# A change to a kernel

A Trainium2 kernel in raw Bass. Each change is traced through the code before it is run; then its result is given, and at the end why.

## The inputs

From the reference program:

~~~python
D_MODEL = 1024
BATCH = 1
SEQ = 256
DEPTH = 2
MLA_HEADS = 8
MLA_Q_RANK = 256
MLA_KV_RANK = 128
MLA_NOPE = 64
MLA_ROPE = 32
MLA_V = 64
MOBA_HEADS = 8
MOBA_HEAD_DIM = 64
MOBA_BLOCK = 256
MOBA_TOPK = 3
MOBA_Q_CHUNK = 32
RET_HEADS = 4
RET_QK_DIM = 64
RET_V_DIM = 128
RET_CHUNK = 128
RET_THETA = 10000.0
ROPE_THETA = 500000.0
PARTIAL_ROPE_DIV = 4
ATTN_Q_BLOCK = 128
D_FF = 4 * D_MODEL
NORM_EPS = 1e-6
GN_EPS = 1e-5
NEG_INF = -1e30
MOBA_W = MOBA_HEADS * MOBA_HEAD_DIM
RET_QK_W = RET_HEADS * RET_QK_DIM
RET_V_W = RET_HEADS * RET_V_DIM
MLA_OUT_W = MLA_HEADS * MLA_V
IN_SPLIT_SIZES = (MLA_Q_RANK, MLA_KV_RANK, MLA_ROPE,
                  MOBA_W, MOBA_W, MOBA_W,
                  RET_QK_W, RET_QK_W, RET_V_W, RET_V_W,
                  D_MODEL, D_MODEL, D_MODEL)
IN_COLS = sum(IN_SPLIT_SIZES)
IN_SPLIT_IDX = tuple(int(i) for i in np.cumsum(IN_SPLIT_SIZES)[:-1])
GRID_W = 64
PLE_DIM = 256
EPS = 1e-6
GLA_HEADS = 4
GLA_DK = 128
GLA_DV = 256
def setup_inputs(seed=0):
    out = dict(first_inputs(seed))
    for name, value in second_inputs(seed + 1).items():
        if name != "x":
            out[name + "_2"] = value
    return out
def setup_inputs(seed=0):
    import zlib
    import numpy as np
    out = dict(_drawn_inputs(seed))
    spreads = {}
    factors = {'mla_q_norm': 8.0,
     'mla_kv_norm': 5.047,
     'ret_gn_w': 3.911,
     'ret_gn_b': 3.734,
     'g_q_norm_2': 8.0,
     'g_k_norm_2': 8.0}
    for name, (base, spread) in spreads.items():
        noise = np.random.default_rng([zlib.crc32(name.encode()), seed]).standard_normal(out[name].shape)
        drawn = base * np.exp(spread * noise) if base else spread * noise
        out[name] = __import__('jax').numpy.asarray(drawn.astype(out[name].dtype))
    for name, factor in factors.items():
        out[name] = (out[name] * factor).astype(out[name].dtype)
    return out
~~~

## The kernel

This version passes the check below. Parts that the changes do not touch are left out, as marked.

~~~python
from contextlib import ExitStack
import numpy as np
import concourse.bass as bass
from concourse import mybir
F32 = mybir.dt.float32
F32R = mybir.dt.float32r
ALU = mybir.AluOpType
ACT = mybir.ActivationFunctionType
AX = mybir.AxisListType
P = 128
TOK = 256
NT = TOK // P
# ... lines 13 to 25 left out
GLA_H, GLA_K, GLA_V, GLA_R, GLA_CHUNK = 4, 128, 256, 16, 64
# ... lines 27 to 79 left out
RING = 4
# ... lines 81 to 84 left out
    def __init__(self, ln, name, weight, tag, k_tiles, col, n, to=0):
        self.ln, self.name, self.weight, self.tag, self.k_tiles = ln, name, weight, tag, k_tiles
        self.col, self.n, self.to = col, n, to
# ... lines 88 to 107 left out
    up = [Chunk(ln, "up", "w_mlp_up", "f", KD, c, COLS, 4 * (c // COLS)) for c in range(0, D_FF, COLS)]
# ... lines 109 to 131 left out
SIGNALS = {
# ... lines 133 to 185 left out
    'low_by_dve'          : [552, 0, 0],
# ... lines 187 to 192 left out
class Plan:
    def __init__(self):
        self.unit, self.base, self.size = [], [], []
        for ln in range(BLOCKS):
            made = units_first(ln) if ln < LAYERS else units_second(ln)
            self.base.append(len(self.unit))
            self.size.append(len(made))
            self.unit += made
        self.n = len(self.unit)
        assert self.n % RING == 0
        self.chunks, uses = [], [0, 0]
        for u, (c, j) in enumerate(self.unit):
            if c not in self.chunks:
                c.first = u
                c.pair = 1 - self.unit[u - 1][0].pair if u else 0
# ... lines 208 to 213 left out
        self.early = {self.base[-1] + i: i for i in range(RING)}
        self.low, made = [], {"low_by_pool": 0, "low_by_dve": 0}
        for c, j in self.unit:
            by = "low_by_pool" if c.name == "up" and c.to >= 8 else "low_by_dve"
            made[by] += 1
            self.low.append((by, made[by]))
    def by_rows(self, c, j):
        return j < 2 and c.ln >= LAYERS and (c.tag in ("f", "g") or c.tag == "x" and c.ln > LAYERS)
    def part(self, ring, u, early=None):
        c = self.unit[u][0]
        tiles, slot = (early, self.early[u]) if early is not None and u in self.early else (ring, u % RING)
        return tiles[:, slot, 0:min(2, c.k_tiles), 0:c.n]
    def before(self, u):
        return u - 2 * RING if u - RING in self.early else u - RING
    def chunk(self, ln, name, to):
        return next(c for c in self.chunks if c.ln == ln and c.name == name and c.to == to)
class Stream:
    def __init__(self, plan, unit, follow):
        self.plan, self.unit, self.follow, self.u, self.ln = plan, unit, follow, 0, 0
    def to(self, n):
        while self.u < self.plan.base[self.ln] + n:
            self.unit(self.u)
            for delay, step in self.follow:
                c = self.plan.ends.get(self.u - delay)
                if c is not None:
                    step(c)
            self.u += 1
# ... lines 241 to 244 left out
        self.ln = ln
class Counts:
    def __init__(self, sems, sent):
        self.sems, self.sent, self.seen, self.own = sems, sent, {}, {}
    def at(self, name, value):
        assert value > 0, (name, value)
        return self.sems[name], value
    def dma(self, name, n):
        return self.at(name, 16 * n)
    def next(self, name, n=1):
        self.skip(name, n)
        return self.at(name, self.seen[name])
    def skip(self, name, n):
        self.seen[name] = self.seen.get(name, 0) + n
    def up(self, name, count=1):
# ... lines 260 to 266 stand in the diff
    return ap.unsqueeze(axis).broadcast_to(shape[:axis] + [count] + shape[axis:])
HALVES = [[(g, t) for t in range(NT)] for g in range(2)]
class Banks:
    def __init__(self):
        self.given, self.uses, self.turn = {}, [0] * 4, 0
    def get(self, key, among=(0, 1, 2, 3)):
        if key not in self.given:
            b = among[self.turn % len(among)]
            self.turn += 1
            self.given[key] = (b, self.uses[b])
            self.uses[b] += 1
        return self.given[key]
# ... lines 279 to 283 left out
def x_gain(ln):
    return 8 * ln if ln < LAYERS else 32 + 8 * (ln - LAYERS)
# ... lines 286 to 289 left out
def build(nc, io, totals, sent):
    ctx = ExitStack()
    with ctx:
        def sb(name, shape, dt=F32):
            return ctx.enter_context(nc.sbuf_tensor(name, shape, dt))
        sb("edge", [P, (nc.sbuf_base + 31) // 32 * -32 % LINE // 4])
        raw = sb("raw", [P, RING, 2, COLS])
        hi = sb("hi", [P, RING, 2, COLS], F32R)
        lo = sb("lo", [P, RING, 2, COLS], F32R)
# ... lines 299 to 310 left out
        hT = [nc.alloc_sbuf_tensor_at(f"hT{i}", [P, 32, TOK], F32R, offset=big + n * 32 * TOK * 4)
              for n, i in enumerate("hl")]
# ... lines 313 to 316 left out
        def at(name, kib, shape, dt=F32, base=arena):
            return nc.alloc_sbuf_tensor_at(name, shape, dt, offset=base + int(kib * 1024))
# ... lines 319 to 341 left out
        hi_early = at("hi_early", 32, [P, RING, 2, COLS], F32R, base=big)
        lo_early = at("lo_early", 48, [P, RING, 2, COLS], F32R, base=big)
        acc = ctx.enter_context(nc.psum_tensor("acc", [P, 4, COLS], F32))
        mix = ctx.enter_context(nc.psum_tensor("mix", [P, 4, COLS], F32))
# ... lines 346 to 351 left out
        def stationary(tag, k):
            if tag in ("x", "m", "f", "g") or (tag, k // 4) in (("gla", 1), ("attn", 0)):
                return [a[:, k, :] for a in xT]
            if tag == "h":
                return [a[:, k, :] for a in hT]
            if tag == "moba":
                return [a[:, k, :] for a in mobaT]
            if tag == "ret":
                return [a[:, k, :] for a in retT]
            at_k = {"lat": k, "kv": 2, "mla": k, "pe": k, "gla": k, "attn": k - 4}[tag]
            return [a[:, at_k, :] for a in oT]
        ident = cst("ident")
        sems = {name: ctx.enter_context(nc.semaphore(name)) for name in [*totals, *ONCE]}
        L = Layout()
        L.acc, L.attn, L.attnT, L.banks, L.const, L.cst, L.gains = acc, attn, attnT, Banks(), const, cst, gains
        L.hi, L.ident, L.kT, L.kd, L.km, L.ks, L.lo = hi, ident, kT, kd, km, ks, lo
        L.mix, L.params, L.pe_rows, L.plan, L.prob, L.probT, L.proj = mix, params, pe_rows, Plan(), prob, probT, proj
        L.qT, L.qd, L.raT, L.raw, L.seenT, L.sems, L.small = qT, qd, raT, raw, seenT, sems, small
        L.soft, L.states, L.tmp, L.vm, L.x, L.y = soft, states, tmp, vm, x, y
        L.junk, L.gain_rows, L.gain_cols, L.embed, L.ple_gate, L.stationary = junk, gain_rows, gain_cols, embed, ple_gate, stationary
        L.ra_rows = ra_rows
        L.gated, L.xT = gated, xT
        L.hi_early, L.lo_early = hi_early, lo_early
        block = ctx.enter_context(nc.Block())
        @block.tensor
        def _(pe):
            tensor_program(nc, pe, Counts(sems, sent), L)
        @block.sync
        def _(sp):
            sync_program(nc, sp, Counts(sems, sent), L, io)
        @block.gpsimd
        def _(pool):
            gpsimd_program(nc, pool, Counts(sems, sent), L)
        @block.scalar
        def _(act):
            scalar_program(nc, act, Counts(sems, sent), L, io)
        @block.vector
        def _(dve):
            vector_program(nc, dve, Counts(sems, sent), L)
KV_BANKS = (((0, 0), (0, 2)), ((0, 1), (1, 3)), ((1, 2),), ((1, 1),))
PLAIN_TURNS, DECAY_UNITS = 12, (3, 5)
INTER_PAIRS = (((0, 1), (1, 0)), ((2, 0), (1, 1)), ((2, 1), (3, 0)))
MLA_START, BEHIND_TURNS = 20, 1
MLA_UNITS = [1, 2, 2, 1, 2, 1, 1, 2, 1, 0]
# ... lines 396 to 401 stand in the diff
    def fill(key, products, among=(0, 1, 2, 3)):
        b, use = L.banks.get((ln, *key), among)
        if use:
            pe.wait_ge(*n.at(f"bank{b}_drained", use))
# ... lines 406 to 414 stand in the diff
                for t in range(NT):
                    yield nc.tensor.transpose(L.mix[0:width, b, i * TOK + t * P:i * TOK + (t + 1) * P], rows(t, k), L.ident)
        fill(key, products, among)
    def turn_half(tag, g, rows, among=(0, 1, 2, 3)):
        for j in (2 * g, 2 * g + 1):
            turn((tag, j), rows, (2 * j, 2 * j + 1), among=among)
    x_tile = lambda t, k: L.x[:, t, k * P:(k + 1) * P]
    y_tile = lambda t, k: L.y[:, t, k * P:(k + 1) * P]
    def products(u, rows, tiles=(0, 1)):
        c, j = L.plan.unit[u]
        hi, lo = L.plan.part(L.hi, u, L.hi_early), L.plan.part(L.lo, u, L.lo_early)
# ... lines 426 to 430 left out
        for t in rows:
            key = (c.ln, "lat", 1) if c.tag == "kv" else (c.ln, c.tag, "rows", t, j) if L.plan.by_rows(c, j) else (c.ln, c.tag, j)
            if key not in turned:
                turned.add(key)
                emptied(key[1:])
        pe.wait_ge(*n.at("hi_ready", u + 1))
        pe.wait_ge(*n.at(*L.plan.low[u]))
        for part in tiles[:c.k_tiles]:
            k = 2 * j + part
            ah, al = L.stationary(c.tag, k)
            for t in rows:
                out = L.acc[:, 2 * c.pair + t, 0:c.n]
                for a, w in ((ah, hi), (ah, lo), (al, hi)):
                    last = nc.tensor.matmul(out, a[:, t * P:(t + 1) * P], w[:, part, :],
# ... lines 445 to 452 stand in the diff
            last = products(u, (0,))
            begun.add(u)
            if L.plan.unit[u][0].final == u:
                last.then_inc(*n.up("rows0_done"))
    def turn_rows(tag, t, rows):
        for j in range(2):
# ... lines 459 to 464 left out
    def scores_of_two(tag, h, product):
        two = [L.banks.get((ln, tag, "s", g), (0, 1, 2)) for g in (h, h + 1)]
        for b, use in two:
            if use:
                pe.wait_ge(*n.at(f"bank{b}_drained", use))
        for i in range(2):
            for g, (b, use) in zip((h, h + 1), two):
                last = product(b, g, i)
                if i:
                    last.then_inc(*n.up(f"bank{b}_filled"))
    def prob_turn(tag, h):
        pe.wait_ge(*n.next("prob_scaled"))
        def products(b):
            for i, c in enumerate((TOK, 0, P)):
                yield nc.tensor.transpose(L.mix[:, b, i * P:(i + 1) * P], L.prob[:, h % 2, c:c + P], L.ident)
        fill((tag, "t", h), products, (0, 1, 2))
    def context_of_two(tag, h, v):
        j, i = h // 4, h // 2 % 2
        b, use = L.banks.get((ln, tag, j), (3,))
        if i == 0 and use:
            pe.wait_ge(*n.at(f"bank{b}_drained", use))
# ... lines 486 to 490 left out
        if i == 1:
            last.then_inc(*n.up(f"bank{b}_filled"))
    def context(tag, h, v, dv, blocks, per):
        g, i = h // per, h % per
        b, use = L.banks.get((ln, tag, "o", g), (3,))
        if i == 0 and use:
            pe.wait_ge(*n.at(f"bank{b}_drained", use))
# ... lines 498 to 502 left out
        if i == per - 1:
            last.then_inc(*n.up(f"bank{b}_filled"))
# ... lines 505 to 526 left out
    def first_layer():
# ... lines 528 to 530 left out
        if ln == 0:
            s.to(6)
            pe.wait_ge(L.sems["gain_rows_loaded"], 16 * (len(GAIN_ROWS) - 1))
# ... lines 534 to 606 left out
    def second_layer():
# ... lines 608 to 628 left out
        pe.wait_ge(*n.dma("walpha_loaded", 8 * (ln - LAYERS + 1)))
# ... lines 630 to 648 left out
        def gla_head(h):
# ... lines 650 to 656 left out
            for first in (0, 2):
                two = [L.banks.get((ln, "gla", "kv", h, i)) for i in (first, first + 1)]
                for b, use in two:
                    pe.wait_ge(*n.at(f"bank{b}_drained", use))
                for m in range(len(KV_BANKS[first])):
                    for (b, use), pairs in zip(two, KV_BANKS[first:first + 2]):
# ... lines 663 to 665 left out
                        if m == len(pairs) - 1:
                            last.then_inc(*n.up(f"bank{b}_filled"))
# ... lines 668 to 694 left out
        for h in range(AQ_H + 2):
# ... lines 696 to 704 left out
            if h >= 2:
                g, i, kv = (h - 2) // 2, h % 2, (h - 2) // (AQ_H // AKV_H)
                b, use = L.banks.get((ln, "gqa", "o", g), (3,))
                emptied(("gqa", "t", h - 2))
                if i == 0 and use:
                    pe.wait_ge(*n.at(f"bank{b}_drained", use))
# ... lines 711 to 714 left out
                if i == 1:
                    last.then_inc(*n.up(f"bank{b}_filled"))
# ... lines 717 to 742 left out
        pe.wait_ge(*n.dma("pe_rows_loaded", ln - LAYERS + 1))
# ... lines 744 to 759 left out
        if ln + 1 < BLOCKS:
# ... lines 761 to 766 left out
            halved.add(s.u)
        s.to(160)
    def rest_of_rows(tag, u):
        first_rows(u + (3 if tag == "x" else 2))
        pe.wait_ge(*n.next("x_rows"))
        turn_rows(tag, 1, x_tile)
        first_rows(u + 4)
# ... lines 774 to 779 stand in the diff
    s = Stream(L.plan, unit, [(TURN, hidden_turn)])
    pe.wait_ge(L.sems["x0_loaded"], 16)
    turn(("x", 0), x_tile, (0, 1))
    pe.wait_ge(L.sems["x0_rest_loaded"], 16)
    turn(("x", 1), x_tile, (2, 3))
    n.skip("x_rows", NT)
    for ln in range(BLOCKS):
        s.enter(ln)
        if ln == LAYERS:
            pe.wait_ge(L.sems["const_loaded"], 32)
# ... lines 790 to 793 left out
def sync_program(nc, sp, n, L, io):
    def unit(u):
        c, j = L.plan.unit[u]
        slot = u % RING
        if u >= RING:
            sp.wait_ge(*n.at(*L.plan.low[u - RING]))
        w = io[c.weight][c.ln % LAYERS]
        if c.k_tiles == 1:
            src, dst = w[:, c.col:c.col + c.n], L.raw[:, slot, 0, 0:c.n]
        else:
            src = w[2 * j * P:(2 * j + 2) * P, c.col:c.col + c.n].rearrange("(k p) n -> p k n", p=P)
            dst = L.raw[:, slot, :, 0:c.n]
        sem, _ = n.up(f"raw{slot}_loaded")
        sp.dma_start(dst, src).then_inc(sem, 16)
    def gain(slot, row):
        if f"gain{slot}_loaded" in n.own:
            sp.wait_ge(*n.at(f"gain{slot}_free", n.own[f"gain{slot}_loaded"]))
        sem, _ = n.up(f"gain{slot}_loaded")
        sp.dma_start(L.gains[:, slot], row.partition_broadcast(P)).then_inc(sem, 16)
    def narrow(parts):
# ... lines 814 to 816 left out
        for row in parts:
            sem, _ = n.up("params_loaded")
            sp.dma_start(L.params[:, col:col + row.shape[-1]], row.partition_broadcast(P)).then_inc(sem, 16)
            col += row.shape[-1]
    s = Stream(L.plan, unit, [])
    for c, sem, units in ((slice(0, 256), "x0_loaded", 1), (slice(256, COLS), "x0_rest_loaded", 2), (slice(COLS, D), "x1_loaded", 4)):
        sp.dma_start(L.x[:, :, c], io["x"][0].rearrange("(t p) d -> p t d", p=P)[:, :, c]).then_inc(L.sems[sem], 16)
# ... lines 824 to 834 stand in the diff
        s.to(140)
    for ln in range(LAYERS, BLOCKS):
        layer = ln - LAYERS
        s.enter(ln)
        s.to(4)
        narrow([io["g_q_norm_2"][layer], io["g_k_norm_2"][layer]])
        sp.wait_ge(*n.at("tmp_free", layer + 1))
# ... lines 842 to 845 left out
        gain(0, io["g_mix_post_2"][layer])
        gain(2, io["g_ple_post_2"][layer])
        gain(1, io["g_ffn_post_2"][layer])
# ... lines 849 to 855 left out
    for t in range(NT):
        for g in range(2):
            sp.wait_ge(*n.next("x_rows"))
            c = slice(g * COLS, (g + 1) * COLS)
            sp.dma_start(out[:, t, c], L.x[:, t, c]).then_inc(L.sems["stored"], 16)
    sp.wait_ge(L.sems["stored"], 16 * 2 * NT)
X_ROWS_BEFORE_LAST = 4 * (1 + 2 * LAYERS + 3 * LAYERS - 1)
def gpsimd_program(nc, pool, n, L):
    for u in range(L.plan.n):
        if L.plan.low[u][0] == "low_by_pool":
            slot = u % RING
            pool.wait_ge(*n.dma(f"raw{slot}_loaded", u // RING + 1))
            pool.wait_ge(*n.at("hi_ready", u + 1))
            nc.gpsimd.tensor_tensor(L.lo[:, slot], L.raw[:, slot], L.hi[:, slot].bitcast(F32), ALU.subtract).then_inc(*n.up("low_by_pool"))
LOWS_AHEAD = 2
PLE_ROOT = -1024 / 27
def gain_col(L, tag, gain, k):
    at = gain + (k % 2 if tag == "gla" else k)
    return L.gain_cols[:, at:at + 1]
VAR, ROOT, NEWTON, MAXIMUM, SHIFT, SUMS, INVERSE, STATS, MOMENTS, PARTS, UNREAD = 0, 32, 64, 96, 100, 104, 120, 136, 184, 200, 204
LASTS = 136
PRE, PRE_F, VAR_X, POST, LATENT, VAR_L, PARTS_2, FINAL, SUM_2 = 208, 210, 212, 214, 216, 220, 224, 228, 230
Q_SCALE, VAR_G, ROOT_G = 232, 248, 136
NEWTON_2 = 256
HALVES_AHEAD = 3
def scalar_program(nc, act, n, L, io):
    ln = 0
    def high(u):
        slot = u % RING
        act.wait_ge(*n.dma(f"raw{slot}_loaded", u // RING + 1))
        if u in L.plan.early:
            out = next(c for c in L.plan.chunks if c.ln == BLOCKS - 2 and c.weight == "w_ffn_out_2" and c.to == COLS)
            act.wait_ge(*n.at("unit_used", out.final + 1))
        elif u >= RING:
            act.wait_ge(*n.at("unit_used", L.plan.before(u) + 1))
        nc.scalar.activation(L.plan.part(L.hi, u, L.hi_early), L.plan.part(L.raw, u), ACT.Copy).then_inc(*n.up("hi_ready"))
    def highs(end):
        for u in range(n.own.get("hi_ready", 0), min(end, L.plan.n)):
            high(u)
    def unit(u):
        highs(u + HALVES_AHEAD + 1)
    def filled(key):
        b, use = L.banks.get((ln, *key))
        act.wait_ge(*n.at(f"bank{b}_filled", use + 1))
        return b
    def empty(key, dst, width, rows=P):
        b = filled(key)
        nc.scalar.activation(dst, L.mix[0:rows, b, 0:width], ACT.Copy).then_inc(*n.up(f"bank{b}_drained"))
    def split(tag, j, tiles=2, gain=None, to=None):
        b = filled((tag, j))
        for i in range(tiles):
            dst = L.stationary(to or tag, 2 * j + i)[0]
            scale = 1.0 if gain is None else gain_col(L, tag, gain, 2 * j + i)
            last = nc.scalar.activation(dst, L.mix[:, b, i * TOK:(i + 1) * TOK], ACT.Copy if gain is None else ACT.Identity, scale=scale)
        last.then_inc(*n.up("half_ready"))
    def split_half(tag, g, gain=None):
        for j in (2 * g, 2 * g + 1):
            split(tag, j, gain=gain)
    def split_rows(tag, t, gain=None):
        for j in range(2):
# ... lines 916 to 918 left out
            else:
                for i in range(2):
                    last = nc.scalar.activation(L.xT[0][:, 2 * j + i, t * P:(t + 1) * P], L.mix[:, b, i * P:(i + 1) * P], ACT.Identity,
                                                scale=gain_col(L, tag, gain, 2 * j + i))
            last.then_inc(*n.up("half_ready"))
# ... lines 924 to 926 left out
    def square_of(c, t):
        if t == 0:
            act.wait_ge(*n.next("rows0_done"))
        else:
            act.wait_ge(*n.at("unit_used", c.final + 1))
        square(pair(c)[:, t], PARTS + c.to // COLS * 2 + t)
    def gated(c, t):
        if t == 0:
            act.wait_ge(*n.next("rows0_done"))
        else:
            act.wait_ge(*n.at("unit_used", c.final + 1))
# ... lines 938 to 944 left out
    def square(src, at, of=D):
# ... lines 946 to 949 left out
    def squares(rows, g, ready="x_rows", parts=PARTS):
        for t in range(NT):
            act.wait_ge(*n.next(ready))
            square(rows[:, t, g * COLS:(g + 1) * COLS], parts + 2 * g + t)
    def softmax_exp(tag, h, scale):
        act.wait_ge(*n.next("shift_ready"))
        g, i, s = h // 4, h % 4, h % 2
        for t, c, w in ((1, 0, TOK), (0, TOK, P)):
            p = L.prob[:, s, c:c + w]
            last = nc.scalar.activation(p, p, ACT.Exp, bias=L.small[:, SHIFT + 2 * s + 1 - t:SHIFT + 2 * s + 2 - t], scale=scale,
                                 accum_out=L.small[:, SUMS + 8 * g + 4 * t + i:SUMS + 8 * g + 4 * t + i + 1])
        last.then_inc(*n.up("prob_ready"))
    def softmax_heads(tag, heads, scale, units):
        for h in range(heads + 2):
            if h < heads:
                softmax_exp(tag, h, scale)
            if h == 6:
                split(tag, 0)
# ... lines 968 to 970 left out
    def pair(c):
        return L.acc[:, 2 * c.pair:2 * c.pair + 2, :]
    def after(c):
        if c.name == "gate" or c.name == "silu" and ln < LAYERS or c.name == "head":
            act.wait_ge(*n.at("unit_used", c.final + 1))
            for t in range(NT):
                last = nc.scalar.activation(L.proj[:, t, c.to:c.to + c.n], pair(c)[:, t, 0:c.n],
                                            ACT.Sigmoid if c.name == "gate" and ln < LAYERS and G_MOBA <= c.to < G_RET else ACT.Identity,
                                            scale=L.small[:, PRE + t:PRE + t + 1])
            last.then_inc(*n.up(f"pair{c.pair}_drained"))
        elif c.name == "q_up":
            act.wait_ge(*n.at("unit_used", c.final + 1))
            for t in range(NT):
                last = nc.scalar.activation(L.y[:, t, c.to:c.to + c.n], pair(c)[:, t, 0:c.n], ACT.Identity, scale=L.small[:, LATENT + t:LATENT + t + 1])
            last.then_inc(*n.up(f"pair{c.pair}_drained"))
        elif c.name == "kv_up":
            act.wait_ge(*n.at("unit_used", c.final + 1))
            for rows, cols in ((L.km[:, :, :, 0:NOPE], slice(0, NOPE)), (L.vm, slice(NOPE, NOPE + MLA_V))):
                for t in range(NT):
                    src = pair(c)[:, t].rearrange("p (h d) -> p h d", h=4)[:, :, cols]
                    last = nc.scalar.activation(rows[:, t, c.to:c.to + 4, :], src, ACT.Identity, scale=L.small[:, LATENT + NT + t:LATENT + NT + t + 1])
            last.then_inc(*n.up(f"pair{c.pair}_drained"))
        elif c.name == "silu":
            act.wait_ge(*n.at("unit_used", c.final + 1))
            for t in range(NT):
                last = nc.scalar.activation(L.proj[:, t, c.to:c.to + COLS], pair(c)[:, t], ACT.Silu, scale=L.small[:, PRE + t:PRE + t + 1])
            last.then_inc(*n.up(f"pair{c.pair}_drained"))
        elif c.name == "glu_gate":
            if c.to == 0:
                act.wait_ge(*n.next("scale_ready"))
            act.wait_ge(*n.at("unit_used", c.final + 1))
            slot = c.to // 4 % 2
            for t in range(NT):
                last = nc.scalar.activation(L.y[:, t, slot * COLS:slot * COLS + c.n], pair(c)[:, t, 0:c.n], ACT.Silu,
                                            scale=L.small[:, PRE_F + t:PRE_F + t + 1])
            last.then_inc(*n.up(f"pair{c.pair}_drained"))
        elif c.name == "normed" and c.weight == "w_ffn_out_2" and c.to == 0:
            act.wait_ge(*n.at("unit_used", c.final + 1))
            for t in range(NT):
                square(pair(c)[:, t], PARTS + t)
    def embedded(c):
        act.wait_ge(*n.at("unit_used", c.final + 1))
        nc.scalar.activation(L.embed[:, :, c.to:c.to + COLS], pair(c), ACT.Copy).then_inc(*n.up(f"pair{c.pair}_drained"))
# ... lines 1014 to 1022 left out
    def hidden(c):
        if c.name == "up" or c.name == "glu_up":
            for j in range(c.to // 2, (c.to + c.n // P) // 2):
                split("h", j)
    def open_next(final=False):
        nonlocal ln
        ln += 1
        split_half("x", 0, x_gain(ln))
        ln -= 1
        squares(L.x, 0)
        if final:
# ... lines 1034 to 1042 stand in the diff
        split("lat", 0, gain=72 + 2 * ln)
        split("lat", 1, 1, gain=76 + ln - 2)
        s.to(MLA_START)
        for j in range(4):
            empty(("mla", "q", j), L.qT[0:QK_D, 2 * j:2 * j + 2, :], 2 * TOK, QK_D)
        s.on(BEHIND_TURNS)
        softmax_heads("mla", MLA_H, QK_D ** -0.5, MLA_UNITS)
        empty(("ret", "q", 0), L.qT[:, 0:2, :], 2 * TOK)
        split("mla", 1)
# ... lines 1052 to 1056 left out
        split("moba", 1)
        if ln == LAYERS - 1:
            act.wait_ge(*n.at("consts_used", 1))
            act.dma_start(L.const[:, P:CONST_COLS[1]], io["const_second"][:, P:]).then_inc(L.sems["const_loaded"], 16)
# ... lines 1061 to 1067 left out
        split_half("ret", 0)
        s.to(66)
        split_half("m", 0)
        s.to(70)
        split_half("m", 1)
        s.to(75)
        split_half("f", 0, f_gain(ln))
        squares(L.x, 0)
        s.to(77)
        squares(L.x, 1)
        s.to(78)
        split_half("f", 1, f_gain(ln))
# ... lines 1080 to 1082 left out
    def second_layer():
        nonlocal ln
        if ln == LAYERS:
            s.to(1)
            squares(L.x, 1)
            s.to(2)
            split_half("x", 1, x_gain(ln))
            squares(L.x, 1, "scaled_rows", PARTS_2)
        else:
            s.to(1)
            split_rows("x", 1, x_gain(ln))
            squares(L.x, 0)
            s.to(2)
            split_half("x", 1, x_gain(ln))
            squares(L.x, 1)
# ... lines 1098 to 1103 left out
        for d in range(2):
            for t in range(NT):
                b = filled(("gla", "z", d, t))
                nc.scalar.activation(L.soft[d][:, t, :], L.mix[:, b, :], ACT.Abs).then_inc(*n.up("magnitude"))
            act.wait_ge(*n.next("magnitude", NT))
            nc.scalar.activation(L.soft[d][:, :, :], L.soft[d][:, :, :], ACT.Exp, scale=-1.0).then_inc(*n.up("logarithm"))
# ... lines 1110 to 1114 left out
        for d in range(2):
            if d:
                act.wait_ge(*n.next("decayed"))
            for j in range(2):
                b = filled(("gla", "cum", d, j))
                nc.scalar.activation(L.qd[:, 2 * j:2 * j + 2, :], L.mix[:, b, :], ACT.Exp)
                nc.scalar.activation(L.kd[:, 2 * j:2 * j + 2, :], L.mix[:, b, :], ACT.Exp, scale=-1.0)
                nc.scalar.activation(L.small[:, LASTS + 16 * d + 8 * j:LASTS + 16 * d + 8 * j + 8],
                                     L.mix[:, b, (0 if d else GLA_CHUNK - 1):2 * TOK:GLA_CHUNK], ACT.Exp).then_inc(*n.up(f"bank{b}_drained"))
            for t in range(NT):
                b = filled(("gla", "rest", d, t))
                nc.scalar.activation(L.ks[:, d, t, :], L.mix[:, b, :], ACT.Exp).then_inc(*n.up(f"bank{b}_drained"))
# ... lines 1127 to 1140 left out
        for var, _, r in keys:
# ... lines 1142 to 1144 left out
        for _, inv, r in keys:
            nc.scalar.activation(r, r, ACT.Identity, scale=L.small[:, inv:inv + 1]).then_inc(*n.up("keys_scaled"))
# ... lines 1147 to 1150 left out
        for h in range(AQ_H + 2):
            if h < AQ_H:
                act.wait_ge(*n.next("shift_ready"))
                b, use = L.banks.get((ln, "gqa", "s", h))
                for t in range(NT):
                    last = nc.scalar.activation(L.attn[:, h % 2, t, :], L.mix[:, b, t * TOK:(t + 1) * TOK], ACT.Exp,
                                                bias=L.small[:, SHIFT + 2 * (h % 2) + t:SHIFT + 2 * (h % 2) + t + 1],
                                                scale=L.small[:, Q_SCALE + 2 * h + t:Q_SCALE + 2 * h + t + 1],
                                                accum_out=L.small[:, SUMS + 4 * (h // 2) + 2 * t + h % 2:SUMS + 4 * (h // 2) + 2 * t + h % 2 + 1])
                last.then_inc(*n.up(f"bank{b}_drained"))
# ... lines 1161 to 1168 left out
            else:
# ... lines 1170 to 1174 left out
                if h in (2, 5):
                    split_half("gla", h // 3, gla_gain(ln))
# ... lines 1177 to 1180 left out
        split_half("attn", 1)
# ... lines 1182 to 1184 left out
        split_half("m", 0)
        s.to(74)
        split_half("m", 1)
        s.to(76)
        split("pe", 0)
# ... lines 1190 to 1206 left out
        squares(L.x, 0)
        s.to(83)
        split_half("f", 1, f_gain(ln))
        squares(L.x, 1)
# ... lines 1211 to 1225 left out
        split_half("g", 1)
# ... lines 1227 to 1245 left out
        if ln + 1 < BLOCKS:
            ln += 1
            split_rows("x", 0, x_gain(ln))
            ln -= 1
            gated(b, 1)
            s.to(160)
            gated_square(a, 1)
        else:
            gated(b, 1)
# ... lines 1255 to 1260 stand in the diff
    act.dma_start(L.gain_rows[row:row + rows, :], gain_source(io, name)).then_inc(L.sems["attn_gain_loaded"], 16)
    act.wait_ge(L.sems["junk_clear"], 1)
# ... lines 1263 to 1274 stand in the diff
        first_layer() if ln < LAYERS else second_layer()
def vector_program(nc, dve, n, L):
    v = nc.vector
    ln = 0
    mix, small, proj, y, x = L.mix, L.small, L.proj, L.y, L.x
    def col(at, w=1):
# ... lines 1281 to 1286 left out
    def low(u):
        if u < L.plan.n and L.plan.low[u][0] == "low_by_dve":
            slot = u % RING
            dve.wait_ge(*n.dma(f"raw{slot}_loaded", u // RING + 1))
            dve.wait_ge(*n.at("hi_ready", u + 1))
            raw, hi, lo = L.plan.part(L.raw, u), L.plan.part(L.hi, u, L.hi_early), L.plan.part(L.lo, u, L.lo_early)
            v.tensor_tensor(lo, raw, hi.bitcast(F32), ALU.subtract).then_inc(*n.up("low_by_dve"))
    lows_made = 2
    def lows(end):
        nonlocal lows_made
        for u in range(lows_made, min(end, L.plan.n)):
            low(u)
        lows_made = max(lows_made, end)
    def unit(u):
        lows(u + LOWS_AHEAD + 1)
    def filled(key):
        b, use = L.banks.get((ln, *key))
        dve.wait_ge(*n.at(f"bank{b}_filled", use + 1))
        return b
    def drain(ins, key):
        b, use = L.banks.get((ln, *key))
        ins.then_inc(*n.up(f"bank{b}_drained"))
        dve.wait_ge(*n.at(f"bank{b}_drained", use + 1))
    def empty(key, dst, width, rows=P):
        b = filled(key)
        drain(v.tensor_copy(dst, mix[0:rows, b, 0:width]), key)
    def split(tag, j, tiles=2, gain=None):
        b, use = L.banks.get((ln, tag, j))
        dve.wait_ge(*n.next("half_ready"))
        for i in range(tiles):
            hi, lo = L.stationary(tag, 2 * j + i)
            src = mix[:, b, i * TOK:(i + 1) * TOK]
            if gain is None:
                last = v.tensor_tensor(lo, src, hi.bitcast(F32), ALU.subtract)
            else:
                last = v.scalar_tensor_tensor(out=lo, in0=src, scalar=gain_col(L, tag, gain, 2 * j + i),
                                              in1=hi.bitcast(F32), op0=ALU.mult, op1=ALU.subtract)
        last.then_inc(*n.up(f"bank{b}_drained"))
    def split_half(tag, g, gain=None):
        for j in (2 * g, 2 * g + 1):
            split(tag, j, gain=gain)
    def split_rows(tag, t, gain=None):
        for j in range(2):
            b, use = L.banks.get((ln, tag, "rows", t, j))
            dve.wait_ge(*n.next("half_ready"))
            if gain is None:
                hi, lo = (a[:, 2 * j:2 * j + 2, t * P:(t + 1) * P] for a in L.xT)
                last = v.tensor_tensor(lo, mix[:, b, 0:TOK].rearrange("p (k c) -> p k c", k=2), hi.bitcast(F32), ALU.subtract)
            else:
                for i in range(2):
                    hi, lo = (a[:, 2 * j + i, t * P:(t + 1) * P] for a in L.xT)
                    last = v.scalar_tensor_tensor(out=lo, in0=mix[:, b, i * P:(i + 1) * P], scalar=gain_col(L, tag, gain, 2 * j + i),
                                                  in1=hi.bitcast(F32), op0=ALU.mult, op1=ALU.subtract)
            last.then_inc(*n.up(f"bank{b}_drained"))
    def inverse_root(var, out, width, halfway=None):
        r, va, a = col(out, width), col(var, width), col(NEWTON, width)
        b = col(NEWTON_2, width)
        link(v.tensor_scalar(r.bitcast(I32), va.bitcast(I32), -0.5, 0x5F3759DF, ALU.mult, ALU.add))
        link(v.tensor_tensor(a, r, r, ALU.mult))
        link(v.scalar_tensor_tensor(out=a, in0=a, scalar=0.375 ** 0.5, in1=va, op0=ALU.mult, op1=ALU.mult))
        link(v.scalar_tensor_tensor(out=b, in0=a, scalar=-10 / 3 * 0.375 ** 0.5, in1=a, op0=ALU.add, op1=ALU.mult))
        link(v.scalar_tensor_tensor(out=r, in0=b, scalar=1.875, in1=r, op0=ALU.add, op1=ALU.mult))
# ... lines 1349 to 1372 left out
    def norm_of_rows(out):
        dve.wait_ge(*n.next("squared", 2 * NT))
        mean_of_parts()
        inverse_root(VAR_X, out, NT)
    def gain_landed(slot):
        dve.wait_ge(*n.dma(f"gain{slot}_loaded", n.own.get(f"gain{slot}_free", 0) + 1))
# ... lines 1379 to 1381 left out
    def add_row(t):
        v.scalar_tensor_tensor(out=x[:, t, :], in0=y[:, t, :], scalar=col(POST + t), in1=x[:, t, :], op0=ALU.mult, op1=ALU.add).then_inc(*n.up("x_rows", 2))
# ... lines 1384 to 1418 left out
    def softmax_shift(tag, h, scale):
# ... lines 1420 to 1422 left out
        key = (tag, "s", h)
        b = filled(key)
        for i, c, w in ((0, 0, TOK), (1, TOK, P)):
            last = v.tensor_tensor_reduce(out=L.prob[:, s, c:c + w], in0=mix[:, b, c:c + w], in1=L.cst("causal")[:, c:c + w],
                                   scale=1.0, scalar=-3e38, op0=ALU.add, op1=ALU.max, accum_out=col(MAXIMUM + 2 * s + i))
        drain(last, key)
        v.tensor_scalar(col(SHIFT + 2 * s, 2), col(MAXIMUM + 2 * s, 2), -scale, None, ALU.mult).then_inc(*n.up("shift_ready"))
# ... lines 1430 to 1449 left out
    def drained(ins, c):
        name = f"pair{c.pair}_drained"
        ins.then_inc(*n.up(name))
        dve.wait_ge(*n.at(name, c.turn + 1))
    def scaled(dst, c, scale, of=lambda a: a):
# ... lines 1455 to 1457 left out
    def read_out(c):
        if c.name in ("gate", "head", "plain", "ple", "q_up", "kv_up", "silu", "glu_gate") or c.name == "normed" and (c.weight == "w_out_2" or c.to):
            return
        dve.wait_ge(*n.at("unit_used", c.final + 1))
        if c.name == "ra":
            two = lambda a: a[:, 0:2 * GLA_R].rearrange("p (d r) -> p d r", d=2)
            scaled(lambda t: L.ra_rows[:, t, :].rearrange("p (d t r) -> p d t r", d=2, t=NT)[:, :, t, 0:GLA_R], c, PRE, two)
            drained(scaled(lambda t: proj[:, t, c.to:c.to + BESIDE_RA], c, PRE, lambda a: a[:, 2 * GLA_R:]), c)
        elif c.name == "p":
            drained(scaled(lambda t: proj[:, t, c.to:c.to + c.n], c, PRE), c)
        elif c.name.startswith("branch"):
# ... lines 1469 to 1475 left out
            drained(v.tensor_tensor(proj[:, :, g:g + COLS], proj[:, :, g:g + COLS], pair(c), ALU.mult), c)
            if c.name not in ("branch_mla", "branch_gla"):
                into = (G_MLA if ln < LAYERS else at2(G_A)) + c.to
                m = proj[:, :, into:into + COLS]
                link(v.tensor_tensor(m, m, proj[:, :, g:g + COLS], ALU.add))
            if c.name in ("branch_moba", "branch_attn"):
                tell("rows_ready")
        elif c.name == "residual":
            for t in range(NT):
                r = x[:, t, c.to:c.to + COLS]
                link(v.tensor_tensor(r, r, pair(c)[:, t], ALU.add), "x_rows")
# ... lines 1487 to 1493 left out
        elif c.name == "up":
# ... lines 1495 to 1497 left out
            drained(last, c)
            r = y[:, :, slot * COLS:(slot + 1) * COLS]
            v.tensor_tensor(r, r, r, ALU.mult).then_inc(*n.up("rows_ready"))
        elif c.name == "glu_up":
# ... lines 1502 to 1507 left out
            drained(last, c)
            tell("rows_ready")
    def hidden(c):
        if c.name == "up" or c.name == "glu_up":
            for j in range(c.to // 2, (c.to + c.n // P) // 2):
                split("h", j)
    def retention_out(step):
        o = y[:, :, COLS:2 * COLS]
        oh = [(t, h, y[:, t, COLS + h * RET_V:COLS + (h + 1) * RET_V]) for t in range(NT) for h in range(RET_H)]
        if step == 0:
            for i, (t, h, r) in enumerate(oh):
                last = v.bn_stats(col(STATS + 6 * i, 6), r)
            link(last)
        elif step == 1:
# ... lines 1522 to 1524 left out
            link(v.tensor_scalar(col(VAR, 8), small[:, MOMENTS + 1:MOMENTS + 16:2], GN_EPS, None, ALU.add))
            inverse_root(VAR, ROOT, 8)
        elif step == 2:
            for i, (t, h, r) in enumerate(oh):
                last = v.tensor_scalar(r, r, col(MOMENTS + 2 * i), col(ROOT + i), ALU.subtract, ALU.mult)
# ... lines 1530 to 1532 left out
        elif step == 4:
            link(v.tensor_tensor(o, o, spread(L.params[:, COLS:2 * COLS], 1, NT), ALU.add))
# ... lines 1535 to 1546 left out
    def open_next(final=False):
        nonlocal ln
        ln += 1
        split_half("x", 0, x_gain(ln))
        ln -= 1
        if final:
            gain_landed(2)
# ... lines 1554 to 1562 stand in the diff
            drain(v.tensor_copy(L.gain_cols[:, first:N_GAIN_ROWS], mix[:, b, first:N_GAIN_ROWS]), ("gain_cols", 1))
            link(v.tensor_tensor(L.gain_cols[:, 32:40], L.gain_cols[:, 32:40], L.gain_cols[:, 64:72], ALU.mult))
            dve.sem_inc(L.sems["gain_cols_ready"], 1)
        tell("rows_ready")
        if ln == 0:
            dve.wait_ge(L.sems["const_loaded"], 16)
        for i, (a, w) in enumerate(((CQ, MLA_Q), (CKV, MLA_KV))):
# ... lines 1570 to 1575 left out
        split("lat", 0, gain=72 + 2 * ln)
        split("lat", 1, 1, gain=76 + ln - 2)
# ... lines 1578 to 1600 left out
        split("mla", 1)
        for h in range(RET_H + 1):
            if h < RET_H:
                key = ("ret", "s", h)
                b = filled(key)
# ... lines 1606 to 1609 left out
            if h in (2, 4):
                g = h // 2 - 1
                key = ("ret", "o", g)
                b = filled(key)
# ... lines 1614 to 1619 left out
        split("moba", 1)
        dve.wait_ge(*n.dma("params_loaded", 2 * (ln + 1)))
        for step, u in enumerate(RET_OUT):
# ... lines 1623 to 1625 left out
        split_half("ret", 0)
        s.to(66)
        split_half("m", 0)
        s.to(70)
        split_half("m", 1)
        s.to(75)
        split_half("f", 0, f_gain(ln))
        s.to(77)
        norm_of_rows(PRE_F)
        s.to(78)
        split_half("f", 1, f_gain(ln))
# ... lines 1637 to 1639 left out
    def gla_states(h):
        for d in range(2):
            for i in range(3):
# ... lines 1643 to 1650 left out
                else:
                    ins = v.scalar_tensor_tensor(out=L.states[:, d, i, :], in0=L.states[:, d, i - 1, :],
# ... lines 1653 to 1659 left out
        at = GLA_V + 512 * kind
# ... lines 1661 to 1665 left out
        for out, table, gain in zip(turns(kind), (c, sn, c, sn), (first, first, second, second)):
# ... lines 1667 to 1688 left out
    def gla_roots():
        link(v.tensor_scalar(col(VAR_G, 8), col(VAR_G, 8), NORM_EPS, None, ALU.add))
        inverse_root(VAR_G, ROOT_G, 8)
        b, use = L.banks.get((ln, "gla", "o", GLA_H - 1))
        dve.wait_ge(*n.at(f"bank{b}_drained", use + 1))
# ... lines 1694 to 1722 left out
    def second_layer():
# ... lines 1724 to 1770 left out
        for j in range(2):
            b, use = L.banks.get((ln, "gla", "q", j))
            dve.wait_ge(*n.at(f"bank{b}_drained", use + 1))
        for d in range(2):
            s.on(1)
            heads = slice(GLA_H * d, GLA_H * (d + 1))
            b, use = L.banks.get((ln, "gla", "cum", d, 1))
            dve.wait_ge(*n.at(f"bank{b}_drained", use + 1))
# ... lines 1779 to 1781 left out
            for t in range(NT):
                b, use = L.banks.get((ln, "gla", "rest", d, t))
                dve.wait_ge(*n.at(f"bank{b}_drained", use + 1))
            link(v.tensor_tensor(L.ks[:, d], L.ks[:, d], proj[:, :, GK:GK + COLS], ALU.mult))
            s.on(DECAY_UNITS[d] - 2)
        for h in range(GLA_H):
# ... lines 1788 to 1798 left out
            if h == 0:
                dve.wait_ge(*n.dma("params_loaded", 2 * LAYERS + 2 * (ln - LAYERS + 1)))
# ... lines 1801 to 1900 left out
        split_half("f", 1, f_gain(ln))
        s.to(86)
        norm_of_rows(PRE_F)
# ... lines 1904 to 1927 left out
        split_half("g", 1)
# ... lines 1929 to 1945 left out
        if ln + 1 < BLOCKS:
# ... lines 1947 to 1951 left out
            split_rows("x", 0, x_gain(ln))
# ... lines 1953 to 1956 left out
        else:
# ... lines 1958 to 1961 left out
            gated(b, 1)
            tell(f"pair{b.pair}_drained")
            gated_with_gain(b, 1)
            tell("gain2_free")
            dve.wait_ge(*n.next("squared", 2))
            mean_of_rows(1)
            inverse_root_of_rows(1)
# ... lines 1969 to 1980 stand in the diff
    tell("x_rows", 2 * NT)
    s = Stream(L.plan, unit, [(EVAC, read_out), (TURN, hidden)])
    for ln in range(BLOCKS):
        s.enter(ln)
        first_layer() if ln < LAYERS else second_layer()
INPUTS = ['x', 'attn_norm', 'w_in', 'mla_q_norm', 'mla_kv_norm', 'mla_w_q_up', 'mla_w_kv_up', 'ret_gn_w', 'ret_gn_b',
 'w_branch_mla', 'w_branch_moba', 'w_branch_ret', 'w_out', 'mlp_norm', 'w_mlp_up', 'w_mlp_down', 'final_norm',
# ... lines 1988 to 2003 left out
~~~

## The check

Each version is built for the chip and then run in the instruction-level simulator with its race detector on. The run must end, and the outputs must be finite and agree with the reference within bounds. A version can fail by a data race, a semaphore race, a deadlock, NaN or inf, wrong values, a read of memory that it has not written, or a refusal by the build. The simulator fills memory that was never written with NaN and refuses most reads of bytes that still belong to an earlier tile. The race detector takes semaphore waits and drains, with what follows from them, as order. Queue order serves between TensorE's matmuls and transposes, except in the row-tile case below; on another engine it does not order a compute instruction's write after an earlier compute instruction's read, whatever the distance. It also counts as data races, when nothing orders them, two engines on one PSUM bank and 32-partition quadrant, reads included; two matmuls from different row tiles of one tiling mode into one bank and quadrant; and two Pool instructions in which different Q7 cores both read or both write the same 16 partitions, the cores being counted from each operand's start partition. A wait on an engine's compute instruction covers its earlier compute instructions. Most reads of SBUF or PSUM bytes last written under another tensor's name are refused, padding included.

## Change 1, to the kernel above

~~~diff
--- before.py
+++ after.py
@@ -260,7 +260,8 @@
         self.own[name] = self.own.get(name, 0) + count
         self.sent[name][0] += count
         return self.sems[name], count
-ONCE = ["x0_loaded", "x0_rest_loaded", "attn_gain_loaded", "x1_loaded", "ident_loaded", "const_loaded", "junk_clear", "stored", "gain_rows_loaded", "gain_cols_ready"]
+ONCE = ["x0_loaded", "x0_rest_loaded", "attn_gain_loaded", "x1_loaded", "ident_loaded", "const_loaded", "junk_clear", "stored", "gain_rows_loaded", "gain_cols_ready", "ones_ready", "ones_free",
+        "first_highs", "first_lows"]
 EVAC, TURN = 1, 3
 def spread(ap, axis, count):
     shape = list(ap.shape)
@@ -396,6 +397,7 @@
 RET_UNITS = [0, 1, 1, 1, 0]
 MOBA_UNITS = [1, 1, 1, 1, 1, 1, 1, 1, 1, 1]
 RET_OUT, RET_TURN = (49, 50, 52, 53, 54, 55), 58
+BUSY = 9
 def tensor_program(nc, pe, n, L):
     ln = 0
     turned = set()
@@ -406,9 +408,11 @@
         for last in products(b):
             pass
         last.then_inc(*n.up(f"bank{b}_filled"))
+    def drained(key):
+        b, use = L.banks.get((ln, *key))
+        return n.at(f"bank{b}_drained", use + 1)
     def emptied(key):
-        b, use = L.banks.get((ln, *key))
-        pe.wait_ge(*n.at(f"bank{b}_drained", use + 1))
+        pe.wait_ge(*drained(key))
     def turn(key, rows, tiles, width=P, among=(0, 1, 2, 3)):
         def products(b):
             for i, k in enumerate(tiles):
@@ -445,8 +449,40 @@
                                             start=(k == 0 and a is ah and w is hi),
                                             stop=(k == c.k_tiles - 1 and a is al))
         return last
+    def first_unit():
+        c, j = L.plan.unit[0]
+        hi, lo = L.plan.part(L.hi, 0), L.plan.part(L.lo, 0)
+        turned.add((0, "x", 0))
+        for part in range(2):
+            ah, al = L.stationary("x", part)
+            waits = ((L.sems["first_highs"], 2), (L.sems["first_lows"], 1), (L.sems["first_lows"], 2)) if part == 0 else \
+                    (n.at("half_ready", 1), n.at(*L.plan.low[0]), drained(("x", 0)))
+            for (a, w), ready in zip(((ah, hi), (ah, lo), (al, hi)), waits):
+                pe.wait_ge(*ready)
+                if part and a is ah and w is hi:
+                    pe.wait_ge(*n.at("hi_ready", 1))
+                for t in range(NT):
+                    last = nc.tensor.matmul(L.acc[:, t, 0:c.n], a[:, t * P:(t + 1) * P], w[:, part, :],
+                                            start=(part == 0 and a is ah and w is hi), stop=False)
+        last.then_inc(*n.up("unit_used"))
+    def second_unit():
+        c, j = L.plan.unit[1]
+        hi, lo = L.plan.part(L.hi, 1), L.plan.part(L.lo, 1)
+        turned.add((0, "x", 1))
+        pe.wait_ge(*n.at("half_ready", 2))
+        for rest, w, ready in ((0, hi, n.at("hi_ready", 2)), (1, hi, drained(("x", 1))), (0, lo, n.at(*L.plan.low[1]))):
+            pe.wait_ge(*ready)
+            for part in range(2):
+                a = L.stationary("x", 2 + part)[rest]
+                for t in range(NT):
+                    last = nc.tensor.matmul(L.acc[:, t, 0:c.n], a[:, t * P:(t + 1) * P], w[:, part, :], start=False, stop=False)
+        last.then_inc(*n.up("unit_used"))
     begun, halved = set(), set()
     def unit(u):
+        if u == 0:
+            return first_unit()
+        if u == 1:
+            return second_unit()
         products(u, (1,) if u in begun else (0, 1), (1,) if u in halved else (0, 1)).then_inc(*n.up("unit_used"))
     def first_rows(end):
         for u in range(max([s.u, *(v + 1 for v in begun)]), L.plan.base[ln] + end):
@@ -774,6 +810,10 @@
         s.to(u + 2)
         pe.wait_ge(*n.next("x_rows", NT))
         turn_half(tag, 1, x_tile)
+    pe.wait_ge(L.sems["ones_ready"], 1)
+    for _ in range(BUSY):
+        last = nc.tensor.matmul(L.acc[:, 3, :], L.hi[:, RING - 1, 0, 0:P], L.hi[:, RING - 1, 0, :], start=True, stop=True)
+    last.then_inc(L.sems["ones_free"], 1)
     pe.wait_ge(L.sems["ident_loaded"], 16)
     pe.wait_ge(L.sems["attn_gain_loaded"], 16)
     turn_gains(0, GAIN_ROWS[0][2])
@@ -824,11 +864,12 @@
         s.to(units)
     for name, row, rows in GAIN_ROWS[1:]:
         sp.dma_start(L.gain_rows[row:row + rows, :], gain_source(io, name)).then_inc(L.sems["gain_rows_loaded"], 16)
+    s.to(8)
     sp.dma_start(L.const[:, P:CONST_COLS[0]], io["const_first"][:, P:]).then_inc(L.sems["const_loaded"], 16)
     for ln in range(LAYERS):
         if ln:
             s.enter(ln)
-        s.to(4)
+        s.to(4 if ln else 12)
         narrow([io[w][ln] for w in ("ret_gn_w", "ret_gn_b")])
         if ln == 1:
             gain(2, io["final_norm"])
@@ -1034,9 +1075,15 @@
             squares(L.x, 0, "scaled_rows", PARTS_2)
     def first_layer():
         s.to(1)
+        if ln == 0:
+            act.wait_ge(L.sems["x1_loaded"], 16)
+            squares(L.x, 0)
+            split_half("x", 1, x_gain(ln))
+            s.to(2)
         squares(L.x, 1)
-        s.to(2)
-        split_half("x", 1, x_gain(ln))
+        if ln:
+            s.to(2)
+            split_half("x", 1, x_gain(ln))
         s.to(10)
         if ln == 0:
             act.wait_ge(L.sems["gain_cols_ready"], 2)
@@ -1255,6 +1302,17 @@
             gated_square(a, 1)
         gated_square(b, 1)
         s.to(160)
+    def first_highs():
+        act.wait_ge(*n.dma("raw0_loaded", 1))
+        b = None
+        for part in range(2):
+            last = nc.scalar.activation(L.plan.part(L.hi, 0)[:, part], L.plan.part(L.raw, 0)[:, part], ACT.Copy)
+            last.then_inc(L.sems["first_highs"], 1) if part == 0 else last.then_inc(*n.up("hi_ready"))
+            if b is None:
+                b = filled(("x", 0))
+            last = nc.scalar.activation(L.stationary("x", part)[0], L.mix[:, b, part * TOK:(part + 1) * TOK], ACT.Identity,
+                                        scale=gain_col(L, "x", x_gain(0), part))
+            last.then_inc(L.sems["first_highs"], 1) if part == 0 else last.then_inc(*n.up("half_ready"))
     s = Stream(L.plan, unit, [(EVAC, after), (TURN, hidden)])
     act.dma_start(L.ident, io["const_first"][:, 0:P]).then_inc(L.sems["ident_loaded"], 16)
     name, row, rows = GAIN_ROWS[0]
@@ -1263,12 +1321,9 @@
     nc.scalar.activation(L.small[:, UNREAD:UNREAD + 1], L.junk[:, 0:1], ACT.Copy).then_inc(*n.up("table_loaded"))
     act.wait_ge(*n.next("table_loaded"))
     act.wait_ge(L.sems["gain_cols_ready"], 1)
-    high(0)
-    split("x", 0, gain=x_gain(0))
+    first_highs()
     split("x", 1, gain=x_gain(0))
     high(1)
-    act.wait_ge(L.sems["x1_loaded"], 16)
-    squares(L.x, 0)
     high(2)
     for ln in range(BLOCKS):
         s.enter(ln)
@@ -1554,9 +1609,13 @@
             scale_rows(0)
     def first_layer():
         s.to(1)
-        norm_of_rows(PRE)
-        s.to(2)
+        if ln:
+            norm_of_rows(PRE)
+            s.to(2)
         split_half("x", 1, x_gain(ln))
+        if ln == 0:
+            s.to(4)
+            norm_of_rows(PRE)
         s.to(7)
         if ln == 0:
             first, b = GAIN_ROWS[0][2], filled(("gain_cols", 1))
@@ -1969,12 +2028,25 @@
             add_normed(1, 0)
             add_normed(1, 1)
             s.to(160)
+    def first_lows():
+        raw, hi, lo = (L.plan.part(a, 0) for a in (L.raw, L.hi, L.lo))
+        dve.wait_ge(*n.dma("raw0_loaded", 1))
+        b, use = L.banks.get((ln, "x", 0))
+        for part in range(2):
+            dve.wait_ge(*((L.sems["first_highs"], 1) if part == 0 else n.at("hi_ready", 1)))
+            last = v.tensor_tensor(lo[:, part], raw[:, part], hi[:, part].bitcast(F32), ALU.subtract)
+            last.then_inc(L.sems["first_lows"], 1) if part == 0 else last.then_inc(*n.up("low_by_dve"))
+            dve.wait_ge(*((L.sems["first_highs"], 2) if part == 0 else n.next("half_ready")))
+            high, rest = L.stationary("x", part)
+            last = v.scalar_tensor_tensor(out=rest, in0=mix[:, b, part * TOK:(part + 1) * TOK], scalar=gain_col(L, "x", x_gain(0), part),
+                                          in1=high.bitcast(F32), op0=ALU.mult, op1=ALU.subtract)
+            last.then_inc(L.sems["first_lows"], 1) if part == 0 else last.then_inc(*n.up(f"bank{b}_drained"))
+    v.memset(L.hi[:, RING - 1, 0, :].bitcast(F32), 1.0).then_inc(L.sems["ones_ready"], 1)
     v.memset(L.junk[:, 0:1], 0.0).then_inc(L.sems["junk_clear"], 1)
     b = filled(("gain_cols", 0))
     drain(v.tensor_copy(L.gain_cols[:, 0:GAIN_ROWS[0][2]], mix[:, b, 0:GAIN_ROWS[0][2]]), ("gain_cols", 0))
     dve.sem_inc(L.sems["gain_cols_ready"], 1)
-    low(0)
-    split("x", 0, gain=x_gain(0))
+    first_lows()
     split("x", 1, gain=x_gain(0))
     low(1)
     dve.wait_ge(L.sems["x1_loaded"], 16)
~~~

### Trace

1. The hunks, in order.
- a. `ONCE` gains `ones_ready`, `ones_free`, `first_highs`, `first_lows`.
- b. Constant `BUSY = 9`.
- c. `drained(key)` is split out of `emptied`; same value `use + 1`.
- d. TensorE `first_unit`, `second_unit` replace `products` for u = 0, 1: read `hi`/`lo` slots 0, 1 and `xT`, write `acc[:, 0:2]`.
- e. TensorE warm-up: wait `ones_ready`, 9 matmuls reading `hi[:, 3, 0]`, writing `acc[:, 3]`, increment `ones_free`.
- f. Sync: `s.to(8)` before the `const` load, `s.to(12)` before `narrow` at ln 0.
- g. ScalarE `first_layer` at ln 0: `x1_loaded` wait, `squares(L.x, 0)`, `split_half("x", 1)` moved.
- h. ScalarE `first_highs`.
- i. ScalarE prologue calls it; the `x1_loaded` wait and `squares` leave.
- j. VectorE `first_layer` at ln 0: `split_half` first, `s.to(4)`, then `norm_of_rows(PRE)`.
- k. VectorE `first_lows`, and a memset of `hi[:, 3, 0, :]`.

2. Is the warm-up legal and are its reads written? `L.hi[:, RING - 1, 0, :]` is slot 3, part 0, written by `v.memset(...bitcast(F32), 1.0)` under the name `hi`. The wait `ones_ready >= 1` orders write before read. The stationary is [128, 128], the moving operand [128, COLS], and the output is one row of `acc`; the `scalar_program` use `mix[0:rows, b, 0:2*TOK]` and the split of D into two COLS halves give COLS = 512, one fp32 bank. Whether the builder accepts an F32R operand produced through an F32 view, the Trainium skill does not say; that stays an open risk of refusal, with no printed line against it. `acc[:, 3]` is later written only by TensorE in queue order, and its readers wait on `unit_used`.

3. Who next writes `hi[:, 3, 0]`? `high(3)`: `slot = 3 % 4 = 3`, output `L.plan.part(L.hi, 3, ...)` = `hi[:, 3, 0:2, 0:c.n]`, which overlaps both warm-up operands. It is issued in ScalarE `first_layer` by `s.to(1)`: `unit(0)` calls `highs(0 + 3 + 1)`, and `n.own["hi_ready"]` is 3 there (one from `first_highs` part 1, `high(1)`, `high(2)`), so `range(3, 4)` runs `high(3)`. Its own waits: `raw3_loaded >= 16`; u = 3 is not early and `u >= RING` is false, so no `unit_used` wait. `ones_free` is incremented and no printed line waits on it. The question: is the overwrite ordered after the warm-up reads some other way?

4. Earlier ScalarE waits. `first_highs` runs `b = filled(("x", 0))`, that is `act.wait_ge(bank{b}_filled, use + 1)`. That increment is attached to the last transpose of `turn(("x", 0), x_tile, (0, 1))` through `last.then_inc(*n.up(f"bank{b}_filled"))`. In TensorE program order the warm-up comes first, then `turn_gains`, then this turn. The check states that a wait on an engine's compute instruction covers its earlier compute instructions, so this wait covers all 9 warm-up matmuls, and through `ones_ready` the memset. ScalarE passes this wait before it issues `high(3)`. The suspicion closes at `filled(("x", 0))`; `ones_free` is a spare semaphore, raised once to 1.

5. `first_highs` counts. Part 0: hi copy gives `first_highs` +1, xT high k = 0 gives +1. Part 1: hi copy gives `hi_ready` = 1, xT high k = 1 gives `half_ready` = 1. The totals of `hi_ready` and `half_ready` equal those of the removed `high(0)` and `split("x", 0)`. Can `first_highs >= 1` be met by the wrong increment? Both come from ScalarE, whose queue the Trainium skill, page "PSUM — Partial Sum Buffer", gives as strict FIFO; value 1 belongs to the hi copy, value 2 to the xT write.

6. Bank conflict on the ("x", 0) bank. ScalarE reads `mix[:, b, 0:256]` (A0) and `mix[:, b, 256:512]` (A1); VectorE reads the same two halves (V0, V1). Two engines on one bank count as a race, reads included. V0 waits `first_highs >= 2`, so A0 precedes V0. V1 waits `half_ready >= 1`, so A1 precedes V1. The remaining pair is V0 against A1.

7. V0 against A1. ScalarE after A0: in part 1 it issues the hi copy, skips `filled` since `b` is no longer None, and issues A1. No wait stands between A0 and A1; `first_lows` is waited on only by TensorE in `first_unit`. So A1 does not follow V0. V0's waits so far: `raw0_loaded`, `first_highs >= 1`, `first_highs >= 2`, and the earlier `filled` and drain of ("gain_cols", 0). None names `hi_ready` or `half_ready`, so V0 does not follow A1. The `hi_ready >= 1` wait comes after V0 in the loop. Both read all 128 partitions of bank b of `mix`: 256 fp32 columns are 1 KiB, so both halves lie in the same 2 KiB bank. The same PSUM page says a different address in the same bank and quadrant still collides, ScalarE read with VectorE read included. In the removed code `split` raised `half_ready` only after both ScalarE reads, and VectorE's `dve.wait_ge(*n.next("half_ready"))` stood before both of its reads; that guard now covers V1 only. This is an unordered pair on every schedule: a data race.

8. `first_unit` operands. Part 0: (ah, hi) after `first_highs >= 2`; (ah, lo) after `first_lows >= 1`; (al, hi) after `first_lows >= 2`. Part 1: `half_ready >= 1` and `hi_ready >= 1`; `low_by_dve >= 1`; `drained(("x", 0))`. Each write is covered. `start` is set once per bank t, at part 0, and banks 0 and 1 are distinct. The code assumes pair 0 for unit 0; the printed line reads `... if u else 0`, which agrees.

9. `second_unit`: k = 2, 3. `half_ready >= 2` is ScalarE's `split("x", 1)`, `hi_ready >= 2` is `high(1)`, then the drain and `low[1]`. Three products times two parts times two rows match `products`; only the order of accumulation differs. `turned` receives both keys.

10. Deadlock in the reordering. Sync `s.to(8)` needs lows 0 to 3: VectorE makes low 2 at `s.to(1)` and lows 3 to 5 at `s.to(4)`. `high(4)` waits `unit_used >= 1`, now issued after ScalarE's `split_half("x", 1)`, whose turns sit in left-out TensorE lines 528 to 530. The `const` load follows unit 7's load, needing low 3 only; `narrow` follows unit 11's, needing low 7, made at `s.to(7)`, before `params_loaded` is awaited. No cycle shows in the printed lines.

11. Moved norms. ScalarE still waits `x1_loaded` before `squares(L.x, 0)`; `x_rows` is consumed in the same order. `norm_of_rows(PRE)` comes after `s.to(4)`; the first chunk, with 8 k-tiles and woven with the second, ends at unit 5 and with EVAC = 1 is read out at u = 6, inside `s.to(7)`, after PRE is formed.

12. Weighing. The overwrite of the warm-up operand is closed by `filled(("x", 0))`. A refusal of the memset-fed F32R matmul is possible but unsupported by a printed line. The unordered ScalarE and VectorE reads of the ("x", 0) bank in step 7 are certain and occur in the prologue. The forecast is a data race reported as a PSUM bank conflict.

Verdict before the run: it fails with a data race (chance of passing: 7 in 100).

### Result

The version failed with a data race.

~~~text
PsumBankConflict: PSUM bank conflict (core 0): DVE READ(mix) and the earlier Activation READ(mix) both use PSUM bank 5, partitions 0-31, and nothing orders them: the earlier instruction is Activation instruction #7 and engine DVE is only synchronized with Activation instructions through #5.
Prior Instruction I-12321 : ACT Activation out=[dt.float32r@xTh_set+256:[[2048, 128], [1, 256]]] in=[dt.float32@mix_set+768:[[2048, 128], [1, 256]], 0, dt.float32@gain_cols_set+1:[[84, 128], [1, 1]], 0] func=ActivationFunctionType.Identity  update:S[half_ready]++1
Current Instruction I-15462 : DVE TensorScalarPtr wait:S[first_highs]>=2 out=[dt.float32r@xTl_set:[[2048, 128], [1, 256]]] in=[dt.float32@mix_set+512:[[2048, 128], [1, 256]], dt.float32@gain_cols_set:[[84, 128], [1, 1]], dt.float32@xTh_set:[[2048, 128], [1, 256]]] op0=AluOpType.mult reverse0=False op1=AluOpType.subtract reverse1=False apply_transpose=False is_tensor_scalar_addr=False is_scalar_tensor_tensor=True is_tensor_tensor_scan=False negate_second_output=False  update:S[first_lows]++1
~~~

## Trying a fix

Step 7 found it: Activation #7 is A1 (`mix_set+768`, raising `half_ready`), the DVE read is V0 (`mix_set+512`). `first_highs>=2` synchronizes DVE only through #5, A0. A1 must wait for V0, `first_lows` = 2, which keeps the split by halves.

~~~diff
--- before.py
+++ after.py
@@ -1311,4 +1311,6 @@
             if b is None:
                 b = filled(("x", 0))
+            else:
+                act.wait_ge(L.sems["first_lows"], 2)
             last = nc.scalar.activation(L.stationary("x", part)[0], L.mix[:, b, part * TOK:(part + 1) * TOK], ACT.Identity,
                                         scale=gain_col(L, "x", x_gain(0), part))
~~~

In part 1 the wait stands after the hi copy and before A1, so V0 precedes A1; V1 still follows A1 through `half_ready`. No cycle arises: V0 needs only `first_highs` 2, which A0 raises earlier. No count changes. The remaining risk is a second fault hidden by the first, most likely in the moved `norm_of_rows(PRE)`, whose ScalarE readers partly rest on left-out lines. A pass is likely. Chance of passing: 85 in 100.

The patched version passed the check.

The pass confirms the cause and the forecast: A1 now follows V0, and no second fault showed. The patch cures the fault; it gives up the overlap of A1 with V0, which is the race itself, and with the part-0 `lo` subtract ahead of V0, and keeps the split by halves. Either order of A1 and V0 would meet the rule: a wait of V0 for `half_ready` would close the pair too, but would hold V0 back until A1 is done. No other printed place needs the same mend. The moved `norm_of_rows(PRE)` passed too, though the forecast's doubt rested partly on left-out lines. The patched version was not run on a chip.

## Why change 1 failed

The rule, from the check and the message: two engines on one PSUM bank and quadrant need an order, reads included. Before the change, `dve.wait_ge(*n.next("half_ready"))` in `split` stood ahead of both VectorE reads.

A chip is exposed too: the Trainium skill, page "PSUM — Partial Sum Buffer", reports that overlapping ScalarE and VectorE reads of disjoint columns of one bank raise `PSUM_COLLISION` and mostly return wrong data; this kernel on a chip is not run.

The trace in hindsight. The forecast before the run of the change was right, and step 7 decided it. The patched version keeps the memset through `bitcast(F32)` and the unwaited `ones_free`, which settles for the check the refusal doubt of step 2 and bears out steps 3 and 4. It also keeps the reorderings of steps 10 and 11, and its pass shows no fault in them. Step 10 rested on left-out TensorE lines; step 11 assumed 8 k-tiles for the first chunk, and step 2 inferred COLS = 512.

To carry over. When a wait that guarded a whole PSUM bank between two engines is split into per-half signals, test each access of one engine against every access of the other to that bank and quadrant, later ones included. Accesses of two engines to disjoint columns of one bank and quadrant still conflict when nothing orders them, reads against reads too.
